# A change to a kernel

A Trainium2 kernel in raw Bass. Each change is traced through the code before it is run; then its result is given, and at the end why.

## The inputs

From the reference program:

~~~python
D_MODEL = 1024
BATCH = 1
SEQ = 128
DEPTH = 1
DEC_BATCH = 1
DEC_SEQ = 512
PAST_LEN = 128
GRID_W = 64
ROPE_BASE = 10000.0
RET_HEADS = 4
RET_DK = 128
RET_DV = 256
RET_CHUNK = 128
DIFF_HEADS = 8
DIFF_DH = 64
Q_BLOCK = 128
FFN_HIDDEN = -(-8 * D_MODEL // (3 * 256)) * 256
RET_QK_W = RET_HEADS * RET_DK
RET_V_W = RET_HEADS * RET_DV
DIFF_QK_W = DIFF_HEADS * 2 * DIFF_DH
DIFF_V_W = DIFF_HEADS * 2 * DIFF_DH
W_IN_COLS = 2 * RET_QK_W + 2 * RET_V_W + 2 * DIFF_QK_W + DIFF_V_W + 2 * D_MODEL
RMS_EPS = 1e-6
GN_EPS = 1e-5
kernel_name = "hybrid_retention_diffattn_dit_step"
~~~

The reference program's inputs, by name, type and shape:

~~~text
x_prompt: float32 [1, 128, 1024]
x_sample: float32 [1, 512, 1024]
state_ret_fwd: float32 [1, 1, 4, 128, 256]
state_ret_bwd: float32 [1, 1, 4, 128, 256]
cache_diff_k: float32 [1, 1, 128, 8, 2, 64]
cache_diff_v: float32 [1, 1, 128, 8, 128]
c: float32 [1, 1024]
c_ctx: float32 [1024]
norm1_g: float32 [1, 1024]
norm2_g: float32 [1, 1024]
w_ada: float32 [1, 1024, 6144]
b_ada: float32 [1, 6144]
w_in: float32 [1, 1024, 8192]
b_gate: float32 [1, 2048]
ret_decay_fwd: float32 [1, 4]
ret_decay_bwd: float32 [1, 4]
ret_gn_g: float32 [1, 1024]
w_ret_out: float32 [1, 1024, 1024]
diff_lambda_q1: float32 [1, 64]
diff_lambda_k1: float32 [1, 64]
diff_lambda_q2: float32 [1, 64]
diff_lambda_k2: float32 [1, 64]
diff_subln_g: float32 [1, 128]
w_diff_out: float32 [1, 1024, 1024]
w_o: float32 [1, 1024, 1024]
w_ffn_gate: float32 [1, 1024, 2816]
w_ffn_up: float32 [1, 1024, 2816]
w_ffn_down: float32 [1, 2816, 1024]
final_norm_g: float32 [1024]
~~~

## The kernel

This version passes the check below. Parts that the changes do not touch are left out, as marked.

~~~python
from contextlib import ExitStack
import numpy as np
import concourse.bass as bass
from concourse import mybir
F32 = mybir.dt.float32
F32R = mybir.dt.float32r
ACT = mybir.ActivationFunctionType
ALU = mybir.AluOpType
AX = mybir.AxisListType
P = 128
D = 1024
KT = D // P
LAT_TILES = 4
TILES = 5
LAT = LAT_TILES * P
TOK = TILES * P
HALF = TOK // 2
UC = 256
BANK = 512
RH = 4
RDV = 256
DH = 8
DHD = 64
FFN = 2816
GRID_W = 64
LAM_INIT = 0.2
RMS_EPS = 1e-6
GN_EPS = 1e-5
KB = 1024
ROW_BADA, ROW_G1, ROW_G2, ROW_BGATE, ROW_C, ROW_CCTX, ROW_GN, ROW_SUBLN = 0, 48, 56, 64, 80, 88, 96, 104
ROWS = 105
PHASES = [("qk_r", 4, "act", "act"), ("v_r", 4, "act", "act"), ("g_r", 4, "act", "act"),
          ("gate_r", 4, "act", "act"), ("gate_d", 4, "act", "act"), ("ret_out", 4, "dve", "dve"),
          ("q_d", 4, "act", "act"), ("k_d", 4, "act", "act"), ("v_d", 4, "act", "act"),
# ... lines 35 to 46 stand in the diff
    last = [("act", 2), ("dve", 2)]
    for name, n, *readers in PHASES:
        first[name], count[name], reader[name] = unit, n, readers
        before[name] = list(last)
        start[name] = dict(total)
# ... lines 52 to 58 stand in the diff
            last[s] = (readers[s], total[readers[s]] + (2 * n - 2 + 2 * s if same else n))
        for e in set(readers):
            total[e] += 2 * n if same else n
        unit += n
    return first, count, reader, before, start
FIRST, COUNT, READER, BEFORE, START = lay_out_phases()
ADA_FIRST = {"gate_r": 0, "gate_d": 4, "ret_out": 8, "v_d": 12}
AHEAD = 1
SETUP_ACT, SETUP_DVE = 14, 8
SHIFT1, SCALE1, GATE1, SHIFT2, SCALE2, GATE2 = (KT * n for n in range(6))
SHIFTED = ("h", "h2")
PBUF = (0, 1, 2, 0, 1)
TBUF = (0, 1, 0, 1, 2)
OUT_ORDER = (4, 1, 2, 0, 3)
def freed_after(name, i, par, j):
    r = READER[name]
    if r[0] == r[1]:
        return i * 4 + (START[name][r[0]] + 2 * par + j + 1)
    return i * 2 + (START[name][r[par]] + j + 1)
def unit_of(name, i, par):
    return i * 2 + (FIRST[name] + par)
def ready(name, i, par, j):
    return i * 4 + (2 * FIRST[name] + 2 * par + j + 1 + AHEAD)
def tile_of(h, t):
    return h + t // TILES, t % TILES, h * TILES + t
def build(nc, a, o):
    with ExitStack() as ctx:
# ... lines 86 to 92 left out
        def sem(name):
            return ctx.enter_context(nc.semaphore(name))
        H, W, A, B, Y, M, S = 0, 40, 88, 128, 148, 168, 188
# ... lines 96 to 109 left out
        w_hi = [at(f"w_hi{s}", W + 16 + 8 * s, [P, KT, UC], F32R) for s in range(2)]
        w_lo = [at(f"w_lo{s}", W + 32 + 8 * s, [P, KT, UC], F32R) for s in range(2)]
# ... lines 112 to 120 left out
        v_r = at("v_r", A + 20, [P, TILES, D])
# ... lines 122 to 131 left out
        g_r = at("g_r", B, [P, TILES, D])
        v_d = at("v_d", B, [P, TILES, D])
        gate_row = at("gate_row", B, [P, 4, D])
# ... lines 135 to 138 left out
        x1 = at("x1", Y, [P, TILES, D])
        k_fb = at("k_fb", M, [P, 2, TILES, P])
        q_fb = at("q_fb", M + 5, [P, 2, LAT_TILES, P])
        state = at("state", M + 9, [P, 2, LAT_TILES, RDV])
# ... lines 143 to 147 left out
        gated = at("gated", M + 10, [P, 2, WC])
# ... lines 149 to 164 left out
        mod = small("mod", [P, 48, 2])
# ... lines 166 to 181 left out
        def bank(b, n=BANK, at_=0):
            return psum[:, b * BANK + at_:b * BANK + at_ + n]
# ... lines 184 to 189 left out
        w_landed = [sem(f"w_landed{s}") for s in range(2)]
        w_hi_done, w_lo_done = sem("w_hi_done"), sem("w_lo_done")
        mm_done = sem("mm_done")
        freed = {"act": sem("freed_act"), "dve": sem("freed_dve")}
        ld_ident, ld_rows, ld_x, ld_kc = sem("ld_ident"), sem("ld_rows"), sem("ld_x"), sem("ld_kc")
        ld_tab, ld_rope, ld_scal, ld_vc = sem("ld_tab"), sem("ld_rope"), sem("ld_scal"), sem("ld_vc")
        ld_x1, ld_fin = sem("ld_x1"), sem("ld_fin")
        ada_a_in = [sem(f"ada_a_in{s}") for s in range(8)]
        ada_b_in = [sem(f"ada_b_in{s}") for s in range(2)]
        r_ctx_out, vd_stored, k_stored, stored = sem("r_ctx_out"), sem("vd_stored"), sem("k_stored"), sem("stored")
        rows_T = sem("rows_T")
        cols_ready = sem("cols_ready")
        kc_ps, kc_done = sem("kc_ps"), sem("kc_done")
        setup_a, setup_v = sem("setup_a"), sem("setup_v")
        dve_step = sem("dve_step")
        sub_ready = sem("sub_ready")
        ada_row_ps, ada_row, ada_cols = sem("ada_row_ps"), sem("ada_row"), sem("ada_cols")
# ... lines 207 to 212 stand in the diff
        rope_in, rope_mul = sem("rope_in"), sem("rope_mul")
        rope_done = sem("rope_done")
        r_k, r_kT, r_kfb, r_s, r_dec = sem("r_k"), sem("r_kT"), sem("r_kfb"), sem("r_s"), sem("r_dec")
        r_q, r_s0, r_kv, r_ends, r_state = sem("r_q"), sem("r_s0"), sem("r_kv"), sem("r_ends"), sem("r_state")
        r_ctx, r_out, r_y, r_bn, r_mv = sem("r_ctx"), sem("r_out"), sem("r_y"), sem("r_bn"), sem("r_mv")
        y_norm, y_gated = sem("y_norm"), sem("y_gated")
        k_ps = sem("k_ps")
        at_z, at_qz, at_s, at_max, at_e = sem("at_z"), sem("at_qz"), sem("at_s"), sem("at_max"), sem("at_e")
        at_r, at_f, at_a, at_T, at_aT, at_o = (sem(n) for n in ("at_r", "at_f", "at_a", "at_T", "at_aT", "at_o"))
        at_oe = sem("at_oe")
        ones_set, gb_diag, gb_ps, gb_row = sem("ones_set"), sem("gb_diag"), sem("gb_ps"), sem("gb_row")
        mix_sum, mix_h, mix_l = sem("mix_sum"), sem("mix_h"), sem("mix_l")
        x1_done = sem("x1_done")
        hid_h, hid_l = sem("hid_h"), sem("hid_l")
        y_done = sem("y_done")
        def act_split(act, unit, s):
            act.wait_ge(w_landed[s], (unit - s) * 8 + 16)
            act.wait_ge(mm_done, unit * 2 - 2 + AHEAD)
            act.activation(w_hi[s][:, :, :], w_raw[s][:, :, :], ACT.Copy).then_inc(w_hi_done, 1)
        def dve_split(dve, unit, s):
            dve.wait_ge(w_hi_done, unit + 1)
            dve.tensor_tensor(w_lo[s][:, :, :], w_raw[s][:, :, :], w_hi[s][:, :, :].bitcast(F32),
                              ALU.subtract).then_inc(w_lo_done, 1)
        def pe_wait_unit(pe, name, i, par):
            r, val = BEFORE[name][par]
            pe.wait_ge(freed[r], val)
            per_pair = 4 if READER[name][0] == READER[name][1] else 2
            pe.wait_ge(freed[READER[name][par]], freed_after(name, i, par, 1) - per_pair)
# ... lines 241 to 247 left out
        def pe_ada_sums(pe, name, i, par):
            pe.wait_ge(ada_step, i * 32 + (16 * (ADA_FIRST[name] + par) + 32))
            return sums_over_partitions(pe, par, bank(4 * par + 3, 4, HALF))
        def pe_T_unit(pe, name, i, par, hi, lo, split=None):
            for j in range(2):
                cs = slice(j * P, (j + 1) * P)
                for k in range(KT):
                    if split and par == 0 and j == 0:
                        pe.wait_ge(split[0], split[1] + k + 1)
                    for n, (w, x) in enumerate(((w_lo[par], hi), (w_hi[par], lo), (w_hi[par], hi))):
                        for h in range(2):
                            last = pe.matmul(bank(4 * par + 2 * j + h, HALF), w[:, k, cs],
                                             x[:, k, h * HALF:(h + 1) * HALF],
                                             start=(k == 0 and n == 0), stop=(k == KT - 1 and n == 2))
                if name in ADA_FIRST and j == 1:
                    last = pe_ada_sums(pe, name, i, par)
                last.then_inc(mm_done, 1)
        def wide(w, k):
# ... lines 266 to 291 stand in the diff
                        pe.wait_ge(ada_step, i * 32 + (16 * (ADA_FIRST[name] + par) + 32))
# ... lines 293 to 299 stand in the diff
                    pe_wait_unit(pe, name, i, par)
                    unit(pe, name, i, par, hi, lo, **kw)
        def pe_to_T(pe, which, src, diagonals=None):
            q = n2t[which]
            readers = (q["f"], q["f2"]) if which in SHIFTED else (q["lo"],)
            def wait_read(k):
                for r in readers:
                    pe.wait_ge(r, k + 1)
            for k in range(KT):
                if k >= 4:
                    wait_read(k - 4)
                b = 2 * (k % 4)
                for t in range(TILES):
                    out, x = bank(b + t // 4, P, (t % 4) * P), src[:, t, k * P:(k + 1) * P]
# ... lines 314 to 316 left out
            wait_read(5 if which == "yg" else 4)
        def in_pair(k):
            return psum[:, 2 * (k % 4) * BANK:2 * (k % 4) * BANK + TOK]
        def modulated(which, shift, k, c, cs):
            return hf[:, k % 3, cs], in_pair(k)[:, cs], sc[:, k, c:c + 1], mod[:, shift + k, c:c + 1]
        def act_to_T_shifted(act, which, hi, shift):
            q = n2t[which]
            def modulate(k):
                act.wait_ge(q["ps"], k + 1)
                if k >= 3:
                    act.wait_ge(q["lo"], k - 2)
                out, x, scale, bias = modulated(which, shift, k, 1, slice(LAT, TOK))
# ... lines 329 to 331 left out
            for k in range(KT):
# ... lines 333 to 336 left out
                act.activation(hi[:, k, :], hf[:, k % 3, :], ACT.Copy).then_inc(q["hi"], 1)
        def dve_to_T_shifted(dve, which, hi, lo, shift):
            q = n2t[which]
            dve.wait_ge(q["scale"], 1)
            for k in range(KT + 2):
                if k < KT:
                    dve.wait_ge(q["ps"], k + 1)
                    if k >= 3:
                        dve.wait_ge(q["lo"], k - 2)
                    out, x, scale, bias = modulated(which, shift, k, 0, slice(0, LAT))
                    dve.tensor_scalar(out, x, scale, bias, ALU.mult, ALU.add).then_inc(q["f2"], 1)
                if k >= 2:
                    dve.wait_ge(q["hi"], k - 1)
                    dve.tensor_tensor(lo[:, k - 2, :], hf[:, (k - 2) % 3, :], hi[:, k - 2, :].bitcast(F32),
                                      ALU.subtract).then_inc(q["lo"], 1)
        def act_to_T(act, which, hi, scale):
            q = n2t[which]
            for k in range(KT):
                act.wait_ge(q["ps"], k + 1)
                act.activation(hi[:, k, :], in_pair(k), ACT.Copy, scale=scale(k)).then_inc(q["hi"], 1)
        def dve_to_T(dve, which, hi, lo, scale):
            q = n2t[which]
            for k in range(KT):
                dve.wait_ge(q["hi"], k + 1)
                dve.scalar_tensor_tensor(lo[:, k, :], in_pair(k), scale(k), hi[:, k, :].bitcast(F32),
                                         ALU.mult, ALU.subtract).then_inc(q["lo"], 1)
# ... lines 363 to 369 left out
        def load_rows(engine, vectors):
            for row, vec in vectors:
                n = vec.shape[0] // P
                engine.dma_start(rows[row:row + n, :], vec.rearrange("(r c) -> r c", c=P)).then_inc(ld_rows, 16)
        block = ctx.enter_context(nc.Block())
        @block.sync
        def _(sp):
# ... lines 377 to 379 left out
            sp.dma_start(x_nat[:, 0:LAT_TILES, :], a["x_sample"][0].rearrange("(t p) c -> p t c", p=P)).then_inc(ld_x, 16)
            sp.dma_start(x_nat[:, LAT_TILES, :], a["x_prompt"][0]).then_inc(ld_x, 16)
# ... lines 382 to 393 left out
            def stream(name, sources):
                with sp.Fori(0, COUNT[name] // 2) as i:
                    for s, (view, col, stride, kt) in enumerate(sources):
                        c = sp.snap(i * stride + col)
                        sp.wait_ge(w_lo_done, unit_of(name, i, s) - 1)
                        sp.dma_start(w_raw[s][:, 0:kt, :], view[:, 0:kt, bass.ds(c, UC)]).then_inc(w_landed[s], 16)
            def columns(view, col, kt=KT):
                return [(view, col, 2 * UC, kt), (view, col + UC, 2 * UC, kt)]
            def stream_wide(name, view, col, kt=KT):
                half = kt // 2
                for i in range(COUNT[name] // 2):
                    for s in range(2):
                        sp.wait_ge(w_lo_done, unit_of(name, i, s) - 1)
                        c = col + i * WC
                        sp.dma_start(w_raw[s][:, 0:2 * half, :].rearrange("p (k h) c -> p k (h c)", h=2),
                                     view[:, s * half:(s + 1) * half, c:c + WC]).then_inc(w_landed[s], 16)
            by_tile = {n: a[n][0].rearrange("(k p) c -> p k c", p=P)
                       for n in ("w_ret_out", "w_diff_out", "w_o", "w_ffn_gate", "w_ffn_up", "w_ffn_down")}
            stream_wide("v_r", w_in, 1024)
            stream_wide("g_r", w_in, 2048)
# ... lines 414 to 418 left out
            stream_wide("v_d", w_in, 5120)
            stream("diff_out", columns(by_tile["w_diff_out"], 0))
            stream_wide("w_o", by_tile["w_o"], 0)
            for third in range(3):
                c0, kt = third * D, min(KT, FFN // P - third * KT)
                stream(f"up{third}", [(by_tile["w_ffn_gate"], c0, UC, KT), (by_tile["w_ffn_up"], c0, UC, KT)])
                stream_wide(f"down{third}", by_tile["w_ffn_down"][:, third * KT:third * KT + kt, :], 0, kt)
            for t in range(TILES):
                sp.wait_ge(y_done, t + 1)
                dst = o["y_prompt"][0] if t == LAT_TILES else o["y_sample"][0, t * P:(t + 1) * P, :]
                sp.dma_start(dst, x1[:, t, :]).then_inc(stored, 16)
# ... lines 430 to 434 left out
        def _(pool):
            pool.dma_start(ident[:, :], a["const_ident"]).then_inc(ld_ident, 16)
            for n, w in enumerate(("ret_decay_fwd", "ret_decay_bwd")):
                pool.dma_start(lg[:, n, :], a[w][0].partition_broadcast(P)).then_inc(ld_scal, 16)
            for n, w in enumerate(("q1", "q2", "k1", "k2")):
# ... lines 440 to 442 left out
            def load_ada(name, i, par):
                u = ADA_FIRST[name] + par
# ... lines 445 to 451 left out
            def swap_halves(name, qk, size, first, tile0, i, par):
                pool.wait_ge(freed["act"], freed_after(name, i, par, 1))
                pool.wait_ge(rope_done, i * 2 + (first + par + AHEAD))
# ... lines 455 to 461 left out
            pool.wait_ge(rope_done, 4 + AHEAD)
# ... lines 463 to 466 left out
            def weigh_queries(h):
                q = qk_r[:, bass.ds(h, 1), 0:LAT].rearrange("p a (c i) -> p (a c) i", i=P)
                for n in range(2):
                    w = w_q[:, n, bass.ds(h, 1), :].to_broadcast([P, LAT_TILES, P])
                    pool.tensor_tensor(q_fb[:, n, :, :], q, w, ALU.mult).then_inc(r_q, 1)
# ... lines 472 to 502 left out
            pool.wait_ge(freed["act"], START["diff_out"]["act"])
            pool.dma_start(o["new_diff_v"][0, 0].rearrange("p h e -> p (h e)"), v_d[:, LAT_TILES, :]).then_inc(vd_stored, 16)
# ... lines 505 to 520 left out
            for n in range(8):
                m = (GATE1 if n < 4 else GATE2) + 4 * (n % 2)
                pool.tensor_tensor(diag[:, n, :, :], ident[:, :].unsqueeze(1).to_broadcast([P, 4, P]),
                                  mod[:, m:m + 4, (n // 2) % 2:(n // 2) % 2 + 1].to_broadcast([P, 4, P]), ALU.mult).then_inc(gb_diag, 1)
            pool.wait_ge(mix_sum, KT)
            pool.dma_start(x1[:, 0:LAT_TILES, :], a["x_sample"][0].rearrange("(t p) c -> p t c", p=P)).then_inc(ld_x1, 16)
            pool.dma_start(x1[:, LAT_TILES, :], a["x_prompt"][0]).then_inc(ld_x1, 16)
            pool.dma_start(fin_g[:, :], a["final_norm_g"].partition_broadcast(P)).then_inc(ld_fin, 16)
        @block.tensor
        def _(pe):
            pe.wait_ge(ld_ident, 16)
            pe.wait_ge(ld_rows, 8 * 16)
            pe.transpose(bank(6, ROWS), rows[0:ROWS, :], ident[0:ROWS, 0:ROWS]).then_inc(rows_T, 1)
            pe.wait_ge(ld_kc, 16)
            for h in range(DH):
                last = pe.transpose(bank(4 + h // 4, P, (h % 4) * P), k_cache[:, h * P:(h + 1) * P], ident[:, :])
                if h == 0:
                    last.then_inc(mm_done, AHEAD)
# ... lines 539 to 544 left out
            pe.wait_ge(freed["act"], 2)
# ... lines 546 to 557 left out
            pe.wait_ge(norm["norm1"]["scaled"], TILES)
            pe.wait_ge(kc_done, 1)
            pe.wait_ge(freed["dve"], 2)
# ... lines 561 to 563 left out
            pe_wide(pe, "g_r", h_hi, h_lo)
            def chunk(c):
                return slice(c * P, (c + 1) * P)
            def keys_and_scores(h):
                pe.wait_ge(r_k, h + 1)
                for c in range(TILES):
                    last = pe.transpose(bank(c // 4, P, (c % 4) * P), k_head[:, chunk(c)], ident[:, :])
                last.then_inc(r_kT, 1)
                for c in range(TILES):
                    q = qk_r[:, bass.ds(h, 1), chunk(c)].rearrange("p a i -> p (a i)")
                    last = pe.matmul(bank(2 + c // 4, P, (c % 4) * P), k_head[:, chunk(c)], q, start=True, stop=True)
                last.then_inc(r_s, 1)
            def states_and_outputs(h, next_too):
                def v_chunk(c):
                    return v_r[:, c, bass.ds(h * RDV, RDV)]
                pe.wait_ge(r_kfb, h * 2 + 2)
                for s in range(4):
# ... lines 581 to 583 left out
                    pe.matmul(bank(4 + s % 2, RDV), k_fb[:, 0, f, :], v_chunk(f), start=True, stop=True)
                    pe.matmul(bank(4 + s % 2, RDV, RDV), k_fb[:, 1, b, :], v_chunk(b), start=True, stop=True).then_inc(r_kv, 1)
# ... lines 586 to 589 left out
                for p_, c in enumerate(OUT_ORDER):
                    pe.wait_ge(r_y, h * TILES + (AHEAD + max(0, p_ - 1)))
                    out = bank(6 + p_ % 2, RDV)
                    if c < LAT_TILES:
                        pe.wait_ge(r_state, h * 3 + (2 if c in (1, 2) else 3))
                        if c in (0, LAT_TILES - 1):
# ... lines 596 to 598 left out
                    pe.matmul(out, s_dec[:, c, :], v_chunk(c), start=(c == LAT_TILES), stop=True).then_inc(r_out, 1)
            pe.wait_ge(freed["act"], START["gate_r"]["act"])
            pe.wait_ge(rope_done, 4 + AHEAD)
# ... lines 602 to 605 left out
            pe.wait_ge(r_y, AHEAD + RH * TILES)
# ... lines 607 to 609 left out
            pe.wait_ge(freed["act"], START["gate_d"]["act"])
# ... lines 611 to 613 left out
            pe_dense(pe, "ret_out", pe_T_unit, yg_hi, yg_lo, split=(n2t["yg"]["lo"], 0))
            pe_dense(pe, "q_d", pe_T_unit, h_hi, h_lo)
            pe_dense(pe, "k_d", pe_T_unit, h_hi, h_lo)
            pe_wide(pe, "v_d", h_hi, h_lo)
            pe.wait_ge(freed["act"], START["diff_out"]["act"])
            pe.wait_ge(rope_done, 12 + AHEAD)
            for h in range(DH):
                last = pe.transpose(bank(6 + h // 4, P, (h % 4) * P), qk_d[:, DH + h, LAT:TOK], ident[:, :])
# ... lines 622 to 624 left out
            def scores(h0, t0, m, first=False):
# ... lines 626 to 629 left out
                if t < LAT_TILES:
                    k = qk_d[:, bass.ds(h + DH, 1), 0:LAT].rearrange("p a i -> p (a i)")
                    pe.matmul(bank(2 * m), qz[:, t, m, :], k, start=True, stop=True)
                    k = kc_T[:, bass.ds(h, 1), :].rearrange("p a i -> p (a i)")
                    last = pe.matmul(bank(2 * m + 1, P), qz[:, t, m, :], k, start=True, stop=True)
                else:
                    k = qk_d[:, bass.ds(h + DH, 1), LAT:TOK].rearrange("p a i -> p (a i)")
                    last = pe.matmul(bank(2 * m, P), qz[:, t, m, :], k, start=True, stop=True)
                last.then_inc(at_s, 1)
            def weights_T(h0, t0, first=False):
# ... lines 640 to 643 left out
                for c in range(TILES if t < LAT_TILES else 1):
                    last = pe.transpose(bank(4 + c // 4, P, (c % 4) * P), probs[:, PBUF[t], 0, c * P:(c + 1) * P], ident[:, :])
                last.then_inc(at_T, 1)
            def outputs(h0, t0):
# ... lines 648 to 650 left out
                out = bank(6 + t % 2, P)
                for c in range(TILES if t < LAT_TILES else 1):
                    if t == LAT_TILES:
                        val = v_d[:, LAT_TILES, bass.ds(h * P, P)]
                    else:
                        val = v_d[:, c, bass.ds(h * P, P)] if c < LAT_TILES else v_cache[:, bass.ds(h * P, P)]
                    last = pe.matmul(out, aT[:, TBUF[t], c, :], val, start=(c == 0),
                                     stop=(c == LAT_TILES or t == LAT_TILES))
# ... lines 659 to 682 left out
            for n in range(8):
                pe.wait_ge(gb_diag, n + 1)
                pe.matmul(bank(n), ones[:, :], diag[:, n, :, :].rearrange("p a b -> p (a b)"),
                          start=True, stop=True).then_inc(gb_ps, 1)
            pe.wait_ge(norm["normo"]["scaled"], TILES)
            pe.wait_ge(gb_row, 8)
            pe_to_T(pe, "od", o_nat)
            pe_dense(pe, "diff_out", pe_T_unit, od_hi, od_lo, split=(n2t["od"]["lo"], 0))
            pe_wide(pe, "w_o", mix_hi, mix_lo, split=(mix_l, 0))
            pe.wait_ge(freed["dve"], START["up0"]["dve"])
            pe.wait_ge(norm["norm2"]["scaled"], TILES)
            pe_to_T(pe, "h2", x1, diag_r)
            tiles = 0
            for third in range(3):
                pe_dense(pe, f"up{third}", pe_T_unit, h2_hi, h2_lo, split=(n2t["h2"]["lo"], 0))
                kt = COUNT[f"up{third}"]
                pe_wide(pe, f"down{third}", hid_hi, hid_lo, kt=kt, split=(hid_l, tiles + AHEAD))
                tiles += kt
        @block.scalar
        def _(act):
            load_rows(act, packed[4:])
            primes = iter(range(16))
            def set_table(func, **kw):
                n = next(primes)
                return act.activation(prime[:, n:n + 1], ident[:, 0:1], func, **kw)
            act.wait_ge(rows_T, 1)
            act.activation(cols[:, :], bank(6, ROWS), ACT.Copy).then_inc(cols_ready, 1)
            for n, row in enumerate((ROW_C, ROW_CCTX)):
                act.activation(silu_c[:, :, n], bank(6, KT, row), ACT.Silu).then_inc(freed["act"], 1)
            def sums(which, src, waste):
                for t in range(TILES):
                    if t:
                        act.wait_ge(norm[which]["sums"], t)
# ... lines 716 to 724 stand in the diff
            def root(which, n):
                act.wait_ge(norm[which]["mean"], 1)
                act.activation(rstd[:, 0:n], rstd[:, 0:n], ACT.Sqrt).then_inc(norm[which]["root"], 1)
            act.wait_ge(ld_x, 32)
            sums("norm1", x_nat, junk)
            root("norm1", TILES)
            act.wait_ge(kc_ps, 1)
            act.activation(kc_T[:, :, :].rearrange("p a b -> p (a b)"), psum[:, 4 * BANK:6 * BANK], ACT.Copy).then_inc(kc_done, 1)
            act.wait_ge(setup_v, 1)
            act.activation(w_k[:, :, :], gam_c[:, :, :], ACT.Exp, scale=-1.0).then_inc(setup_a, 1)
            act.wait_ge(setup_v, 2)
            act.activation(stats[:, 8:16], gam_c[:, :, :].rearrange("p a b -> p (a b)"), ACT.Ln).then_inc(setup_a, 1)
            act.wait_ge(setup_v, 4)
            act.activation(lamv[:, 0:2], lamv[:, 0:2], ACT.Exp).then_inc(setup_a, 1)
            act.activation(gam_c[:, :, :], lg[:, :, :], ACT.Exp, scale=float(P)).then_inc(setup_a, 1)
# ... lines 740 to 750 left out
            act.activation(w_hi[0][:, :, :], w_raw[0][:, :, :], ACT.Copy).then_inc(w_hi_done, 1)
# ... lines 752 to 758 left out
            def dense_wide(name, evacuate, peel=False):
                groups = COUNT[name] // 2
                for i in range(groups):
# ... lines 762 to 764 left out
                    if name in ADA_FIRST:
                        act.wait_ge(mm_done, 2 * unit_of(name, i, 0) + 2 + AHEAD)
                        copy_ada(name, i, 0, bank(ada_wide_bank(i, 0), 4)).then_inc(ada_copied, 1)
                    if not (peel and i == groups - 1):
                        act_split(act, unit_of(name, i, 1) + 1, 0)
                    evacuate(i)
            def copy_ada(name, i, par, sums=None):
                if sums is None:
                    sums = bank(4 * par + 3, 4, HALF)
                return act.activation(mod[:, bass.ds(i * 4 + (GATE1 + 2 * (ADA_FIRST[name] + par)), 2), :],
                                      sums.rearrange("p (m s) -> p m s", s=2), ACT.Copy)
            def copy_T(name, dst, tile0, scale):
                def evacuate(i, par):
                    for j in range(2):
                        act.wait_ge(mm_done, ready(name, i, par, j))
                        act.activation(one_tile(dst, i * 4 + (tile0 + 2 * par + j)), T_tile(4 * par + 2 * j), ACT.Copy,
                                       scale=scale).then_inc(freed["act"], 1)
                return evacuate
            def copy_N(name, dst, func, after=0):
# ... lines 784 to 794 stand in the diff
            set_table(ACT.Silu)
            dense_wide("g_r", copy_N("g_r", g_r, ACT.Silu, after=4))
            def copy_keys(h):
                act.activation(k_head[:, :], qk_r[:, bass.ds(h + RH, 1), :].rearrange("p a i -> p (a i)"), ACT.Copy).then_inc(r_k, 1)
            def weigh_keys(h):
                act.wait_ge(r_kT, h + 1)
                for n in range(2):
                    act.activation(k_fb[:, n, :, :].rearrange("p a b -> p (a b)"), psum[:, 0:TOK], ACT.Copy,
                                   scale=w_k[:, n, bass.ds(h, 1)]).then_inc(r_kfb, 1)
            def store_and_evacuate(h, next_too):
                if next_too:
                    act.wait_ge(r_s, h + 1)
                    copy_keys(h + 1)
                act.wait_ge(r_kv, h * 4 + 4)
                act.activation(kv_ctx[:, :], bank(5), ACT.Copy).then_inc(r_ctx, 1)
# ... lines 810 to 812 left out
                for n, dst in enumerate(("new_ret_fwd", "new_ret_bwd")):
                    act.dma_start(o[dst][0, 0, bass.ds(h, 1)].rearrange("h k v -> k (h v)"),
                                  kv_ctx[:, n * RDV:(n + 1) * RDV]).then_inc(r_ctx_out, 16)
                for p_, c in enumerate(OUT_ORDER):
                    act.wait_ge(r_out, h * TILES + (p_ + 1))
                    act.activation(y_nat[:, c, bass.ds(h * RDV, RDV)], bank(6 + p_ % 2, RDV), ACT.Copy).then_inc(r_y, 1)
                act.wait_ge(r_ctx_out, h * 32 + 32)
            set_table(ACT.Copy).then_inc(r_y, AHEAD)
# ... lines 821 to 827 left out
            act.wait_ge(norm["normy"]["scaled"], 1)
# ... lines 829 to 833 left out
            def gate(name, dst, col0):
                def evacuate(i, par):
                    if name == "gate_r":
                        normalize_head(i * 2 + par)
                    for j in range(2):
                        act.wait_ge(mm_done, ready(name, i, par, j))
                        if j == 1:
                            copy_ada(name, i, par)
                        tile = i * 4 + (2 * par + j)
                        act.activation(one_tile(dst, tile), T_tile(4 * par + 2 * j), ACT.Sigmoid,
                                       bias=cols[:, bass.ds(tile + (ROW_BGATE + col0), 1)]).then_inc(freed["act"], 1)
# ... lines 845 to 852 left out
            dense_wide("v_d", copy_N("v_d", v_d, ACT.Copy, after=12))
# ... lines 854 to 856 left out
            def exp(h0, t0, m):
                h, t, n = tile_of(h0, t0)
                size = TOK if t < LAT_TILES else P
# ... lines 860 to 865 left out
            def evacuate_T(h0, t0):
                h, t, n = tile_of(h0, t0)
                size = TOK if t < LAT_TILES else P
# ... lines 869 to 871 left out
            def evacuate_o(h0, t0):
                h, t, n = tile_of(h0, t0)
                act.wait_ge(at_o, n + 1)
                if t == LAT_TILES:
                    act.wait_ge(k_stored, 16)
                act.wait_ge(at_oe, n + 2)
                act.activation(junk_o[:, :], bank(6 + t % 2, P), ACT.Square, scale=sm[:, t, 4:5],
                               accum_out=stats[:, bass.ds(n, 1)])
                act.activation(o_nat[:, t, bass.ds(h * P, P)], bank(6 + t % 2, P), ACT.Copy, scale=sm[:, t, 4:5]).then_inc(at_oe, 1)
# ... lines 881 to 906 left out
            for n in range(8):
                act.wait_ge(gb_ps, n + 1)
                act.activation(gate_row[:, n // 2, (n % 2) * BANK:(n % 2 + 1) * BANK], bank(n), ACT.Copy).then_inc(gb_row, 1)
# ... lines 910 to 917 left out
            set_table(ACT.Copy).then_inc(norm["norm2"]["sums"], AHEAD)
            set_table(ACT.Sqrt)
            dense_wide("w_o", block_sums("norm2", "w_o", 0))
            root("norm2", TILES)
            act_to_T_shifted(act, "h2", h2_hi, SHIFT2)
            def up(third):
                name = f"up{third}"
                def evacuate(i, par):
                    for j in range(2):
                        if par == 0:
                            act.wait_ge(freed["dve"], i * 2 + START[name]["dve"])
                            act.wait_ge(mm_done, ready(name, i, 0, j))
                            act.activation(in_halves(silu_g[:, j, :]), T_tile(2 * j), ACT.Silu).then_inc(freed["act"], 1)
                        else:
                            act.wait_ge(freed["dve"], freed_after(name, i, 1, j))
# ... lines 933 to 937 left out
            for third in range(3):
                dense(f"up{third}", up(third))
                if third == 2:
                    set_table(ACT.Copy).then_inc(norm["normf"]["sums"], AHEAD)
                dense_wide(f"down{third}", block_sums("normf", "down2", 30) if third == 2 else lambda i: None, peel=third == 2)
            root("normf", TILES)
        @block.vector
        def _(dve):
# ... lines 946 to 960 left out
            def total_of_blocks(which):
                dve.wait_ge(norm[which]["sums"], 2 * TILES + AHEAD)
                link(dve.reduce_sum(stats[:, 20:20 + TILES], stats[:, 0:2 * TILES].rearrange("p (t u) -> p t u", u=2), axis=AX.X))
            def mean(which, n, scale, eps, first=0):
                dve.tensor_scalar(rstd[:, 0:n], stats[:, first:first + n], scale, eps, ALU.mult, ALU.add).then_inc(norm[which]["mean"], 1)
            def inverse(which, n):
                dve.wait_ge(norm[which]["root"], 1)
                link(dve.reciprocal(rstd[:, 0:n], rstd[:, 0:n]))
            dve.memset(ones_col[:, :], 1.0).then_inc(ada_step, 16)
            for n, ahead in enumerate((rope_done, hid_l, x1_done)):
                dve.memset(spare[:, n:n + 1], 0.0).then_inc(ahead, AHEAD)
# ... lines 972 to 976 left out
            dve.wait_ge(norm["norm1"]["sums"], TILES)
            mean("norm1", TILES, 1.0 / D, RMS_EPS)
            inverse("norm1", TILES)
            for t in range(TILES):
                dve.tensor_scalar(x_nat[:, t, :], x_nat[:, t, :], rstd[:, t:t + 1], None, ALU.mult).then_inc(norm["norm1"]["scaled"], 1)
            y, u, t0, t1, log1p = flat(w_k), flat(gam_c), stats[:, 16:24], stats[:, 24:32], stats[:, 8:16]
            dve.wait_ge(setup_a, 1)
            dve.tensor_scalar(u, y, 1.0, None, ALU.add).then_inc(setup_v, 1)
# ... lines 985 to 1008 left out
            dve.tensor_scalar(w_k[:, :, :], w_k[:, :, :], P ** -0.5, None, ALU.mult).then_inc(setup_v, 1)
            dve.tensor_scalar(decay[:, :, :], decay[:, :, :], P ** -0.5, None, ALU.mult).then_inc(setup_v, 1)
            dve.wait_ge(freed["act"], 2)
# ... lines 1012 to 1018 left out
            for n, m in enumerate((SHIFT1, SCALE1)):
                last = dve.tensor_tensor(mod[:, m:m + KT, :], bank(7, 2 * KT, 2 * m).rearrange("p (m s) -> p m s", s=2),
                                         cols[:, ROW_BADA + m:ROW_BADA + m + KT].unsqueeze(2).to_broadcast([P, KT, 2]), ALU.add)
                last.then_inc(freed["dve"], 1)
            dve.wait_ge(freed["dve"], 2)
            dve.tensor_scalar(sub_gain[:, :], cols[:, ROW_SUBLN:ROW_SUBLN + 1], 1.0 - LAM_INIT, None, ALU.mult).then_inc(sub_ready, 1)
            def scales(which, m, gain):
                dve.wait_ge(dve_step, steps[0])
                (dve.scalar_tensor_tensor(sc[:, :, :], mod[:, m:m + KT, :], 1.0,
                                              cols[:, gain:gain + KT].unsqueeze(2).to_broadcast([P, KT, 2]), ALU.add, ALU.mult)
                 .then_inc(n2t[which]["scale"], 1))
            scales("h", SCALE1, ROW_G1)
            dve_to_T_shifted(dve, "h", h_hi, h_lo, SHIFT1)
            def ada_partial(name, i, par):
                u = ADA_FIRST[name] + par
                for k in range(KT):
                    half = 2 * k // KT
                    if k % (KT // 2) == 0:
                        dve.wait_ge(ada_b_in[half], i * 32 + 16 * (u + 1))
                    ada_terms(k, par, ada_b[half][:, k % (KT // 2), :], ada_step, i * 32 + (16 + 16 * u))
            def dense(name, evacuate):
                with dve.Fori(0, COUNT[name] // 2) as i:
                    for par in range(2):
                        dve_split(dve, unit_of(name, i, par) + 1, 1 - par)
                        if name in ADA_FIRST:
                            ada_partial(name, i, par)
                        evacuate(i, par)
            def dense_wide(name, evacuate):
                groups = COUNT[name] // 2
                for i in range(groups):
                    for par in range(2):
                        if not (name == "down2" and i == groups - 1 and par == 1):
                            dve_split(dve, unit_of(name, i, par) + 1, 1 - par)
                        if name == "v_d" and not (i == groups - 1 and par == 1):
                            ada_partial(name, i + par, 1 - par)
                    evacuate(i)
            def rotate(name, qk, first, tile0, swaps, before):
                def evacuate(i, par):
                    x = qk[:, bass.ds(i * 4 + (tile0 + 2 * par), 2), 0:LAT]
                    dve.wait_ge(freed["act"], freed_after(name, i, par, 1))
                    dve.wait_ge(rope_done, i * 2 + (first + par + AHEAD))
                    dve.tensor_tensor(rope_tmp[:, :, :], x, rope[:, 0:1, :].to_broadcast([P, 2, LAT]), ALU.mult).then_inc(rope_mul, 1)
                    dve.wait_ge(rope_in, i * (32 * swaps) + (before + 16 * swaps * (par + 1)))
                    dve.tensor_tensor(swapped[:, :, :], swapped[:, :, :], rope[:, 1:2, :].to_broadcast([P, 2, LAT]), ALU.mult).then_inc(rope_mul, 1)
                    dve.wait_ge(rope_mul, i * 4 + (2 * (first + par) + 2))
                    dve.tensor_tensor(x, rope_tmp[:, :, :], swapped[:, :, :], ALU.add).then_inc(rope_done, 1)
# ... lines 1065 to 1068 left out
            dense_wide("v_r", nothing)
            dense_wide("g_r", nothing)
            with dve.Fori(0, RH) as h:
                dve.wait_ge(r_s0, h * 32 + 32)
                for s in range(3):
# ... lines 1074 to 1076 left out
                    for n, (c_to, c_from) in enumerate(((s + 1, s), (2 - s, 3 - s))):
                        last = dve.scalar_tensor_tensor(state[:, n, c_to, :], state[:, n, c_from, :] if s else s_ends[:, n, :],
                                                        gam_c[:, n, bass.ds(h, 1)], bank(4 + s % 2, RDV, n * RDV), ALU.mult, ALU.add)
                    last.then_inc(r_state, 1)
                    if s == 1:
                        dve.wait_ge(r_s, h + 1)
                        dve.tensor_tensor(s_dec[:, :, :], psum[:, 2 * BANK:2 * BANK + TOK].rearrange("p (c i) -> p c i", i=P),
                                          decay[:, bass.ds(h, 1), :].to_broadcast([P, TILES, P]), ALU.mult).then_inc(r_dec, 1)
                for p_, c in enumerate(OUT_ORDER):
                    dve.wait_ge(r_y, h * TILES + (p_ + 1 + AHEAD))
# ... lines 1087 to 1094 left out
            dve.tensor_scalar(rstd[:, 0:n], mean_var[:, :, 1], GN_EPS, None, ALU.add).then_inc(norm["normy"]["mean"], 1)
            inverse("normy", n)
            dve.scalar_tensor_tensor(rstd[:, n:2 * n], mean_var[:, :, 0], -1.0, rstd[:, 0:n], ALU.mult, ALU.mult).then_inc(norm["normy"]["scaled"], 1)
            def gate_head(i, par):
                hs = bass.ds((i * 2 + par) * RDV, RDV)
                dve.wait_ge(y_norm, (i * 2 + par) * TILES + TILES)
                dve.tensor_tensor(y_nat[:, :, hs], y_nat[:, :, hs], g_r[:, :, hs], ALU.mult).then_inc(y_gated, 1)
# ... lines 1102 to 1105 left out
            def gated_ret(i, par):
                for j in range(2):
                    dve.wait_ge(mm_done, ready("ret_out", i, par, j))
                    if j == 1:
                        dve.tensor_copy(mod[:, bass.ds(i * 4 + (GATE1 + 2 * (ADA_FIRST["ret_out"] + par)), 2), :],
                                        bank(4 * par + 3, 4, HALF).rearrange("p (m s) -> p m s", s=2))
                    x = one_tile(mixT, i * 4 + (2 * par + j))
                    dve.tensor_tensor(x, T_tile(4 * par + 2 * j), x, ALU.mult).then_inc(freed["dve"], 1)
            dense("ret_out", gated_ret)
            ada_partial("v_d", 0, 0)
# ... lines 1116 to 1118 left out
            dense_wide("v_d", nothing)
            dve.wait_ge(freed["act"], START["diff_out"]["act"])
            dve.wait_ge(freed["dve"], START["diff_out"]["dve"])
            link(dve.tensor_tensor(mod[:, GATE1:, :], mod[:, GATE1:, :],
                                   cols[:, ROW_BADA + GATE1:ROW_BADA + 48].unsqueeze(2).to_broadcast([P, 32, 2]), ALU.add))
            scales("h2", SCALE2, ROW_G2)
            def maximum(h0, t0, m):
                h, t, n = tile_of(h0, t0)
                size = TOK if t < LAT_TILES else P
# ... lines 1128 to 1130 left out
            def weights(h0, t0, part):
                h, t, n = tile_of(h0, t0)
                size = TOK if t < LAT_TILES else P
                p0, p1 = probs[:, PBUF[t], 0, 0:size], probs[:, PBUF[t], 1, 0:size]
                if part == 0:
# ... lines 1136 to 1138 left out
                    dve.tensor_scalar(sm[:, t, 6:7], sm[:, t, 5:6], sm[:, t, 2:3], lamv[:, 2:3], ALU.mult, ALU.mult).then_inc(at_f, 1)
                else:
                    dve.wait_ge(at_f, n + 1)
                    dve.scalar_tensor_tensor(p0, p1, sm[:, t, 6:7], p0, ALU.mult, ALU.add).then_inc(at_a, 1)
# ... lines 1143 to 1169 left out
            for t in range(TILES):
                x = o_nat[:, t, :].rearrange("p (h e) -> p h e", e=P)
                dve.tensor_tensor(x, x, r[:, :, t:t + 1].to_broadcast([P, DH, P]), ALU.mult).then_inc(norm["normo"]["scaled"], 1)
            dve_to_T(dve, "od", od_hi, od_lo, subln_gain)
            def mixed(i, par):
                for j in range(2):
                    tile = i * 4 + (2 * par + j)
                    g, x = one_tile(gate_d, tile), one_tile(mixT, tile)
                    dve.wait_ge(mm_done, ready("diff_out", i, par, j))
                    dve.tensor_tensor(g, T_tile(4 * par + 2 * j), g, ALU.mult).then_inc(freed["dve"], 1)
                    dve.wait_ge(freed["dve"], freed_after("diff_out", i, par, j))
                    dve.tensor_tensor(x, x, g, ALU.add).then_inc(mix_sum, 1)
                for j in range(2):
                    tile = i * 4 + (2 * par + j)
                    dve.wait_ge(mix_h, i * 4 + (2 * par + j + 1))
                    dve.tensor_tensor(one_tile(mix_lo, tile), one_tile(mixT, tile), one_tile(mix_hi, tile).bitcast(F32),
                                      ALU.subtract).then_inc(mix_l, 1)
# ... lines 1187 to 1206 stand in the diff
            total_of_blocks("norm2")
            mean("norm2", TILES, 1.0 / D, RMS_EPS, first=20)
            inverse("norm2", TILES)
            for t in range(TILES):
                dve.tensor_scalar(diag_r[:, t, :], ident[:, :], rstd[:, t:t + 1], None, ALU.mult).then_inc(norm["norm2"]["scaled"], 1)
            dve_to_T_shifted(dve, "h2", h2_hi, h2_lo, SHIFT2)
            def hidden(third):
                name = f"up{third}"
                base = sum(COUNT[f"up{n}"] for n in range(third))
                def evacuate(i, par):
                    if par == 0:
                        return
                    for j in range(2):
                        dve.wait_ge(mm_done, ready(name, i, 1, j))
                        dve.wait_ge(freed["act"], freed_after(name, i, 0, j))
                        dve.wait_ge(hid_l, i * 2 + (base + AHEAD))
                        dve.tensor_tensor(in_halves(hid_f[:, j, :]), T_tile(4 + 2 * j), in_halves(silu_g[:, j, :]),
                                          ALU.mult).then_inc(freed["dve"], 1)
# ... lines 1225 to 1238 left out
            for t in range(TILES):
                dve.scalar_tensor_tensor(x1[:, t, :], x1[:, t, :], rstd[:, t:t + 1], fin_g[:, :], ALU.mult, ALU.mult).then_inc(y_done, 1)
# ... lines 1241 to 1273 left out
~~~

## The check

Each version is built for the chip and then run in the instruction-level simulator with its race detector on. The run must end, and the outputs must be finite and agree with the reference within bounds. A version can fail by a data race, a semaphore race, a deadlock, NaN or inf, wrong values, a read of memory that it has not written, or a refusal by the build. The simulator fills memory that was never written with NaN and refuses most reads of bytes that still belong to an earlier tile.

## Change 1, to the kernel above

~~~diff
--- before.py
+++ after.py
@@ -35,12 +35,11 @@
           ("diff_out", 4, "dve", "dve"), ("w_o", 4, "dve", "dve"),
           ("up0", 8, "act", "dve"), ("down0", 4, "dve", "dve"), ("up1", 8, "act", "dve"),
           ("down1", 4, "dve", "dve"), ("up2", 6, "act", "dve"), ("down2", 4, "dve", "dve")]
-WIDE = {"v_r": 0, "g_r": 2, "v_d": 0, "w_o": 0, "down0": 0, "down1": 0, "down2": 0}
+WIDE = ("v_r", "g_r", "v_d", "w_o", "down0", "down1", "down2")
 WC = 2 * UC
-def wide_bank(name, i, t):
-    return (5 * (WIDE[name] + i) + t) % 8
-def wide_order(name, i):
-    return (3, 4, 0, 1, 2) if name in ("down0", "down1") and i == 1 else range(TILES)
+WIDE_BANKS = ((0, 1, 2, 6, 7), (3, 4, 5, 6, 7))
+def wide_ready(name, i, t):
+    return (2 * WIDE.index(name) + i) * LAT_TILES + t + 1
 def lay_out_phases():
     first, count, reader, before, start = {}, {}, {}, {}, {}
     unit, total = 0, {"act": 2, "dve": 2}
@@ -52,7 +51,7 @@
         same = readers[0] == readers[1]
         if name in WIDE:
             total[readers[0]] += TILES * (n // 2)
-            last = [(readers[0], total[readers[0]] - 3), (readers[0], total[readers[0]])]
+            last = [(readers[0], total[readers[0]] - 4), (readers[0], total[readers[0]])]
             unit += n
             continue
         for s in range(2):
@@ -207,6 +206,7 @@
         ada_pre = sem("ada_pre")
         ada_step = sem("ada_step")
         ada_copied = sem("ada_copied")
+        wide_done = sem("wide_done")
         norm = {n: {q: sem(f"{n}_{q}") for q in ("sums", "mean", "root", "scaled")}
                 for n in ("norm1", "normy", "normo", "norm2", "normf")}
         n2t = {n: {q: sem(f"{n}_{q}") for q in ("ps", "f", "f2", "hi", "lo", "scale")} for n in ("h", "yg", "od", "h2")}
@@ -266,26 +266,40 @@
             return w[:, 2 * k:2 * k + 2, :].rearrange("p a b -> p (a b)")
         def pe_wide(pe, name, hi, lo, kt=KT, split=None):
             r, half = READER[name][0], kt // 2
+            def wait_free(i, t):
+                if i == 0 and t in (0, LAT_TILES - 1):
+                    e, val = BEFORE[name][t // (LAT_TILES - 1)]
+                    pe.wait_ge(freed[e], val)
+                if i == 1 and t >= LAT_TILES - 1:
+                    pe.wait_ge(freed[r], START[name][r] + t + 1)
+                if i == 1 and name in ADA_FIRST and t == 0:
+                    pe.wait_ge(ada_copied, 2)
+            def products(i, par, t, kk):
+                k, ts = par * half + kk, slice(t * P, (t + 1) * P)
+                for n, (w, x) in enumerate(((w_lo[par], hi), (w_hi[par], lo), (w_hi[par], hi))):
+                    last = pe.matmul(bank(WIDE_BANKS[i][t]), x[:, k, ts], wide(w, kk),
+                                     start=(k == 0 and n == 0), stop=(k == kt - 1 and n == 2))
+                return last
             for i in range(COUNT[name] // 2):
                 for par in range(2):
                     pe.wait_ge(w_lo_done, unit_of(name, i, par) + 1)
-                    for kk in range(half):
-                        k = par * half + kk
-                        if split and i == 0:
-                            pe.wait_ge(split[0], split[1] + k + 1)
+                    if split and i == 0 and par == 0:
+                        for kk in range(half):
+                            pe.wait_ge(split[0], split[1] + kk + 1)
+                            for t in range(TILES):
+                                if kk == 0:
+                                    wait_free(i, t)
+                                last = products(i, par, t, kk)
+                    else:
                         for t in range(TILES):
-                            if k == 0:
-                                if i == 0 and t in (0, LAT_TILES):
-                                    e, val = BEFORE[name][t // LAT_TILES]
-                                    pe.wait_ge(freed[e], val)
-                                if name in ADA_FIRST and i == 1 and t == 1:
-                                    pe.wait_ge(ada_copied, 2)
-                                if i == 1 and t >= 3:
-                                    pe.wait_ge(freed[r], START[name][r] + t - 2)
-                            ts = slice(t * P, (t + 1) * P)
-                            for n, (w, x) in enumerate(((w_lo[par], hi), (w_hi[par], lo), (w_hi[par], hi))):
-                                last = pe.matmul(bank(wide_bank(name, i, t)), x[:, k, ts], wide(w, kk),
-                                                 start=(k == 0 and n == 0), stop=(k == kt - 1 and n == 2))
+                            if par == 0:
+                                wait_free(i, t)
+                            for kk in range(half):
+                                if split and i == 0 and t == 0:
+                                    pe.wait_ge(split[0], split[1] + par * half + kk + 1)
+                                last = products(i, par, t, kk)
+                            if par == 1 and t < LAT_TILES:
+                                last.then_inc(wide_done, 1)
                     if name in ADA_FIRST:
                         if i == 1 and par == 0:
                             pe.wait_ge(freed[r], START[name][r] + TILES)
@@ -293,7 +307,12 @@
                         last = sums_over_partitions(pe, par, bank(ada_wide_bank(i, par), 4))
                     last.then_inc(mm_done, 2)
         def ada_wide_bank(i, par):
-            return 6 + par if i == 0 else 3 + par
+            return 3 * (1 - i) + par
+        def wait_tile(engine, name, i, t):
+            if t < LAT_TILES:
+                engine.wait_ge(wide_done, wide_ready(name, i, t))
+            else:
+                engine.wait_ge(mm_done, ready(name, i, 1, 1))
         def pe_dense(pe, name, unit, hi, lo, **kw):
             with pe.Fori(0, COUNT[name] // 2) as i:
                 for par in range(2):
@@ -716,9 +735,9 @@
                     act.activation(waste[:, :], src[:, t, :], ACT.Square, accum_out=stats[:, t:t + 1]).then_inc(norm[which]["sums"], 1)
             def block_sums(which, name, done0):
                 def evacuate(i):
-                    for n, t in enumerate(wide_order(name, i)):
-                        act.wait_ge(x1_done, done0 + TILES * i + n + 1 + AHEAD)
-                        act.wait_ge(norm[which]["sums"], i * TILES + n + AHEAD)
+                    for t in range(TILES):
+                        act.wait_ge(x1_done, done0 + TILES * i + t + 1 + AHEAD)
+                        act.wait_ge(norm[which]["sums"], i * TILES + t + AHEAD)
                         act.activation(junk2[:, 0:WC], x1[:, t, i * WC:(i + 1) * WC], ACT.Square,
                                        accum_out=stats[:, t * 2 + i:t * 2 + i + 1]).then_inc(norm[which]["sums"], 1)
                 return evacuate
@@ -784,11 +803,11 @@
                 def evacuate(i):
                     if after:
                         act.wait_ge(rope_done, after + AHEAD)
-                    act.wait_ge(mm_done, ready(name, i, 1, 1))
-                    if name in ADA_FIRST:
-                        copy_ada(name, i, 1, bank(ada_wide_bank(i, 1), 4)).then_inc(ada_copied, 1)
                     for t in range(TILES):
-                        act.activation(dst[:, t, i * WC:(i + 1) * WC], bank(wide_bank(name, i, t)), func).then_inc(freed["act"], 1)
+                        wait_tile(act, name, i, t)
+                        if name in ADA_FIRST and t == LAT_TILES:
+                            copy_ada(name, i, 1, bank(ada_wide_bank(i, 1), 4)).then_inc(ada_copied, 1)
+                        act.activation(dst[:, t, i * WC:(i + 1) * WC], bank(WIDE_BANKS[i][t]), func).then_inc(freed["act"], 1)
                 return evacuate
             dense("qk_r", copy_T("qk_r", qk_r, 0, 1.0))
             dense_wide("v_r", copy_N("v_r", v_r, ACT.Copy))
@@ -1187,20 +1206,16 @@
             dense("diff_out", mixed)
             def residual(name, g, done0):
                 def evacuate(i):
-                    dve.wait_ge(mm_done, ready(name, i, 1, 1))
                     cs = slice(i * WC, (i + 1) * WC)
-                    order = wide_order(name, i)
-                    for n0 in range(0, TILES, 2):
-                        pair = list(enumerate(order))[n0:n0 + 2]
-                        for n, t in pair:
-                            row = gate_row[:, 2 * g + t // LAT_TILES, cs]
-                            if done0 + TILES * i + n >= 2:
-                                dve.wait_ge(x1_done, done0 + TILES * i + n - 1 + AHEAD)
-                            dve.tensor_tensor(gated[:, n % 2, :], bank(wide_bank(name, i, t)), row, ALU.mult).then_inc(freed["dve"], 1)
-                        for n, t in pair:
-                            x = x1[:, t, cs]
-                            dve.wait_ge(freed["dve"], START[name]["dve"] + TILES * i + n + 1)
-                            dve.tensor_tensor(x, x, gated[:, n % 2, :], ALU.add).then_inc(x1_done, 1)
+                    for t in range(TILES):
+                        n = done0 + TILES * i + t
+                        wait_tile(dve, name, i, t)
+                        if n >= 2:
+                            dve.wait_ge(x1_done, n - 1 + AHEAD)
+                        dve.tensor_tensor(gated[:, n % 2, :], bank(WIDE_BANKS[i][t]), gate_row[:, 2 * g + t // LAT_TILES, cs],
+                                          ALU.mult).then_inc(freed["dve"], 1)
+                        dve.wait_ge(freed["dve"], START[name]["dve"] + TILES * i + t + 1)
+                        dve.tensor_tensor(x1[:, t, cs], x1[:, t, cs], gated[:, n % 2, :], ALU.add).then_inc(x1_done, 1)
                 return evacuate
             dve.wait_ge(ld_x1, 32)
             dense_wide("w_o", residual("w_o", 0, 0))
~~~

### Trace

1. Hunks in diff order.
 - `WIDE` becomes a tuple; `wide_bank` and `wide_order` go; `WIDE_BANKS` and `wide_ready` arrive (PSUM banks, semaphore targets).
 - `lay_out_phases`: the first exit threshold of a wide phase moves from total-3 to total-4.
 - New semaphore `wide_done`.
 - `pe_wide`: loop order, waits (`freed`, `ada_copied`, `split`), per-tile increments of `wide_done`.
 - `ada_wide_bank` becomes 3,4 for i=0 and 0,1 for i=1; `wait_tile` is new.
 - `block_sums`: tile order is always 0..4.
 - `copy_N`: waits per tile; the second `copy_ada` moves to t=4.
 - `residual`: waits per tile, `gated` slot by global n, multiply and add alternate.

2. Semaphore counts of `wide_done`. The increment is `if par == 1 and t < LAT_TILES: last.then_inc(wide_done, 1)`, in the else branch. The split branch needs `par == 0`, so every par 1 passes through the else branch. Each group gives 4 increments. Each wide phase has COUNT 4, hence 2 groups. For v_r the targets are 1..4 and 5..8; for g_r 9..16; for w_o (index 3) 25..32; for down2 (index 6) 49..56. The tuple order is the phase order, so the targets equal the running count. All increments come from TensorE, whose matmuls complete in program order by the Trainium skill's TensorE page. No other increment can meet a wait.

3. Tile 4 waits `mm_done` at `ready(name, i, 1, 1)` = 4i+2·FIRST+4+AHEAD. PE adds 2 per unit, so this is exactly the end of unit (i,1). For t=4 the matmul carries no `wide_done`, so `last.then_inc(mm_done, 2)` adds a single increment to it. In v_d `last` is the sums instruction instead. Par 0 matmuls carry only `mm_done`. No instruction carries two increments here.

4. Are the banks free at the start of a wide phase? After a dense phase, `BEFORE[0]` covers banks 0-3 and `BEFORE[1]` banks 4-7. Tiles 0,1,2 of i=0 use banks 0,1,2 after the first wait; tiles 3,4 use 6,7 after the wait at t=3. down0 after up0 waits ACT for 0-3 and DVE for 4-7, matching the `T_tile(2 * j)` and `T_tile(4 + 2 * j)` readers. After a wide phase (v_r to g_r): total-4 is START+6, that is all of i=0 plus tile 0 of i=1 (bank 3). Banks 0,1,2 were evacuated in i=0. Tile 3 waits the total, so bank 6 and all the rest are free. Closed.

5. Group i=1 uses 3,4,5,6,7. Banks 3,4,5 were covered by the `BEFORE[1]` wait at t=3 of i=0, and nothing wrote them since except the ada sums. Bank 6 needs tile 3 of i=0: `START + t + 1` = START+4, its fourth release. Bank 7: START+5. Both are exact.

6. Exit into a dense phase, for instance down0 to up1: par 0 writes banks 0-3 after total-4. Bank 3 belongs to tile 0 of i=1, the sixth release, and 10-4=6. Par 1 writes 4-7 after the total. Had total-3 stayed, it would only wait longer. Closed.

7. The ada sums in v_d. For i=0 the banks are 3 and 4, disjoint from 0,1,2,6,7, and the preceding k_d is waited for at t=0 and t=3, both before the par 0 sums. PE then enters i=1 tile 0 in bank 3 after `ada_copied` 2. ACT increments once after the par 0 `mm_done`, and again at t=4 of i=0. Is this a cycle? The second copy needs `mm_done` of unit (0,1), which PE gives before entering i=1, and tiles 0..3 need `wide_done` already given. No cycle. For i=1 the sums use banks 0 and 1; PE waits START+TILES, so tiles 0 and 1 of i=0 are out. Those copies read banks that PE next writes in attention, which follows `pe.wait_ge(freed["act"], START["diff_out"]["act"])`. The last release comes from the ACT tile 4 instruction issued after the copy, and ScalarE's queue is strict FIFO by the Trainium skill's PSUM page. The copy also ends with its own increment. Closed.

8. PSUM collisions while evacuation overlaps matmuls. While tile 0 of i=0 (bank 0) is read, PE writes bank 1, then 2, 6, 7, then 3,4,5 of the next group, plus in v_d ada bank 4. Bank 0 or 1 is written in i=1 only after START+5. Reader and writer never share a bank. Accumulation: the `start` flag is `k == 0 and n == 0`, once per tile on its own bank; `stop` is at k = kt-1. With kt=6, half=3, par 1 reaches k=5. Running whole tiles instead of interleaving them changes no sums.

9. Split waits. At w_o i=0 par 0: thresholds kk+1 before each kk. At par 1: `split[1] + par * half + kk + 1` at t=0 for each kk, so later tiles find all k landed. For down2: kt=6, thresholds up to tiles+AHEAD+6, the former maximum. At i=1 no wait is needed, as before.

10. What did the old whole-unit `mm_done` wait protect besides PSUM? `wide_done` of t=0 in par 1 still follows the `w_lo_done` wait for unit (i,1), all split waits and all bank waits. Only later matmuls of par 1 and the par 1 ada sums are no longer behind it. Those matmuls read hi, lo and w. v_r goes to A+20, g_r and v_d to B, x1 to Y, `gated` to M+10, while `w_hi` and `w_lo` lie in the W region. Does `gate_row` land before DVE reads it? PE waits `gb_row` 8 before diff_out, so `wide_done` 25 implies it. The addresses of `h_hi`, `mix_hi`, `hid_hi` and the ada buffers are left out. The printed lines show x1 loaded, and g_r live through gate_r's ada sums, so those regions are not shared with such operands there.

11. `residual`. For n=0,1 there is no wait and the slots are 0,1. For n=2: `x1_done` >= 1+AHEAD, meaning add 0 is complete, and it read slot 0. For n=5 (i=1,t=0): slot 1, `x1_done` >= 4+AHEAD, so add 3, the last reader of slot 1, is done. For n=39: 38+AHEAD, add 37. Multiply to add is a same-engine read after write, guarded by `freed["dve"]` at START+TILES·i+t+1, which is this multiply's own increment. The done0 values of the down calls are left out on DVE; 30 for down2 on ACT matches 10 adds per phase. Bank and gate row both use t, so row LAT_TILES picks the context gate.

12. ACT `block_sums`: add number done0+5i+t is tile t in the new order, so `x1_done` at +1+AHEAD covers x1[:, t, cs]. The removed reordering affected only down0 and down1, where no sums run.

13. Progress in down0: PE i=1 par 0 needs the split made by DVE before evacuating i=0. PE i=1 t=3 needs release 4, which needs only `wide_done` of i=0. DVE i=1 par 0 then follows the evacuation of i=0, which needs unit (0,1) finished, already behind PE. ACT's `act_split` for the next slot waits for the completed par 0 unit before evacuating. The lines before it in `dense_wide` are left out but unchanged. No cycle.

14. Legality: matmul outputs remain one bank of 512 fp32. Operands of the DVE and ACT instructions keep their shapes and memories. One semaphore is added; no printed use of the removed names remains.

15. Weighing: no fault found. The riskiest new access is the ACT/DVE read of a tile bank while PE still runs the same unit. It is closed by `last.then_inc(wide_done, 1)` on that tile's last matmul, with the `START[name][r] + t + 1` wait guarding reuse. The next riskiest is bank 3 and 4 reuse in v_d, closed by `pe.wait_ge(ada_copied, 2)`. The forecast is a pass, with residual doubt over left-out buffer addresses.

Verdict before the run: it passes the check (chance of passing: 90 in 100).

### Result

The version passed the check. It also gave the right result on a Trainium2 chip.

## Why change 1 passed

A near version failed with a data race:

~~~text
RaceCondition: Single-core race (core 0)
READ(mod) without proper synchronization with prior op WRITE(mod) which is Activation instruction #241, but this READ is only synchronized with Activation instructions through #240.
Prior Instruction I-6915 : ACT Activation out=[dt.float32@mod_set+92:[[96, 128], [1, 4]]] in=[dt.float32@psum_set+512:[[4096, 128], [1, 4]], 0, 1, 0] func=ActivationFunctionType.Copy  update:S[ada_copied]++1
Current Instruction I-8863 : DVE TensorTensor wait:S[freed_dve]>=10 out=[dt.float32@mod_set+32:[[96, 128], [1, 64]]] in=[dt.float32@mod_set+32:[[96, 128], [1, 64]], dt.float32@cols_set+16:[[105, 128], [1, 32], [0, 2]]] op=AluOpType.add  update:S[dve_step]++1
~~~

From that version to this one:

~~~diff
--- before.py
+++ after.py
@@ -806,7 +806,7 @@
                     for t in range(TILES):
                         wait_tile(act, name, i, t)
+                        if name in ADA_FIRST and t == LAT_TILES:
+                            copy_ada(name, i, 1, bank(ada_wide_bank(i, 1), 4)).then_inc(ada_copied, 1)
                         act.activation(dst[:, t, i * WC:(i + 1) * WC], bank(WIDE_BANKS[i][t]), func).then_inc(freed["act"], 1)
-                    if name in ADA_FIRST:
-                        copy_ada(name, i, 1, bank(ada_wide_bank(i, 1), 4)).then_inc(ada_copied, 1)
                 return evacuate
             dense("qk_r", copy_T("qk_r", qk_r, 0, 1.0))
~~~

The easiest place to break is the last gate copy of v_d. `copy_ada(name, i, 1, bank(ada_wide_bank(i, 1), 4))` writes `mod` for i=1, and DVE later adds the bias over `mod[:, GATE1:, :]`. DVE waits on no `ada_copied`. Its ACT guard is `dve.wait_ge(freed["act"], START["diff_out"]["act"])`, whose last increment is v_d's tile 4 evacuation.

This version issues the copy under `t == LAT_TILES`, before that evacuation. ScalarE is strict FIFO (the Trainium skill's PSUM page), and the simulator's message counts synchronization by ACT instruction number, so the tile 4 release covers the copy.

The near version issued the copy after the tile loop. Its message names I-6915, writing `mod_set+92`: column GATE1 + 26 + 4 = 46, times 2, is 92. Its source, `psum_set+512`, is bank 1, which equals `ada_wide_bank(1, 1)`. The reader is I-8863, synchronized only through Activation #240 while the copy is #241; #240 is likely the tile 4 evacuation.

In PSUM, `pe.wait_ge(freed[r], START[name][r] + t + 1)` guards the reuse of banks 6 and 7 in i=1. Tiles 0 to 3 are read after the `wide_done` increment on their last matmul, and tile 4 after the unit's `mm_done`.

The trace in hindsight. The forecast was right. Step 7 decided it in part: it noted that the last release is "the ACT tile 4 instruction issued after the copy". It used that only for PSUM banks and never followed the written `mod` to DVE's bias add, the access the near version's race exposes; step 15 omits it too.

Step 3: v_r is not in `ADA_FIRST`, and the only wide phase with ada sums is v_d. Its conclusion about increments stands.

Step 5 is loose in "Banks 3,4,5 were covered by the `BEFORE[1]` wait at t=3": after an up phase, bank 3 is ACT's and is already covered by `BEFORE[0]` at t=0; `BEFORE[1]` directly covers 4 and 5. The conclusion stands.

Step 10 rested on left-out buffer addresses and step 13 partly on left-out lines; the pass settles those doubts for the simulator, and the chip run gave right results.

To carry over. When a whole-unit wait is split into per-tile waits, follow each side copy in the evacuation loop to its reader on another engine, and check that the reader waits, directly or through another engine, on an increment carried by the copy itself or by a compute instruction or drain that the same in-order engine issues after the copy.
